# A change to a kernel

A Trainium2 kernel in raw Bass for eight cores. Each change is traced through the code before it is run; then its result is given, and at the end why.

## The inputs

From the reference program:

~~~python
D_MODEL = 1024
BATCH = 1
SEQ = 1024
DEPTH = 1
HEAD_DIM = 64
N_Q_HEADS = 8
N_KV_HEADS = 2
Q_PER_KV = N_Q_HEADS // N_KV_HEADS
ATTN_WIDTH = N_Q_HEADS * HEAD_DIM
KV_WIDTH = N_KV_HEADS * HEAD_DIM
WINDOW = 128
BLOCK = 128
N_BUCKETS = 32
MAX_DISTANCE = 128
CONV_WIDTH = D_MODEL - ATTN_WIDTH
CONV_GROUPS = 8
CONV_K = 3
IN_PROJ_WIDTH = ATTN_WIDTH + 2 * KV_WIDTH + 3 * CONV_WIDTH
D_FF = -(-8 * D_MODEL // (3 * 256)) * 256
N_MOD = 6
EPS = 1e-6
NEG_INF = -1e30
kernel_name = "hymba_swa_sink_shortconv_adaln_block"
_drawn_inputs = setup_inputs
def setup_inputs(seed: int = 0) -> dict:
    key = jax.random.key(seed)
    ks = jax.random.split(key, 20)
    f32 = jnp.float32
    n = lambda k, shape, scale: (jax.random.normal(k, shape, f32) * scale)
    return {
        "x": n(ks[0], (BATCH, SEQ, D_MODEL), 1.0),
        "c": n(ks[1], (BATCH, D_MODEL), 1.0),
        "rel_bias": n(ks[2], (N_BUCKETS, N_Q_HEADS), 0.5),
        "w_ada": n(ks[3], (DEPTH, D_MODEL, N_MOD * D_MODEL), D_MODEL ** -0.5),
        "b_ada": n(ks[4], (DEPTH, N_MOD * D_MODEL), 0.01),
        "g_norm1": 1.0 + n(ks[5], (DEPTH, D_MODEL), 0.02),
        "w_in": n(ks[6], (DEPTH, D_MODEL, IN_PROJ_WIDTH), D_MODEL ** -0.5),
        "sinks": n(ks[7], (DEPTH, N_Q_HEADS), 1.0),
        "conv_w": n(ks[8], (DEPTH, CONV_K, CONV_WIDTH), CONV_K ** -0.5),
        "g_attn_out": 1.0 + n(ks[9], (DEPTH, ATTN_WIDTH), 0.02),
        "g_conv_out": 1.0 + n(ks[10], (DEPTH, CONV_WIDTH), 0.02),
        "w_out": n(ks[11], (DEPTH, D_MODEL, D_MODEL), D_MODEL ** -0.5),
        "g_norm2": 1.0 + n(ks[12], (DEPTH, D_MODEL), 0.02),
        "w_gu": n(ks[13], (DEPTH, D_MODEL, 2 * D_FF), D_MODEL ** -0.5),
        "w_down": n(ks[14], (DEPTH, D_FF, D_MODEL), D_FF ** -0.5),
        "g_final": 1.0 + n(ks[15], (D_MODEL,), 0.02),
    }
def setup_inputs(seed=0):
    import zlib
    import numpy as np
    out = dict(_drawn_inputs(seed))
    spreads = {}
    factors = {'b_ada': 3.245,
     'g_norm1': 3.761,
     'sinks': 29.827,
     'g_attn_out': 69.672,
     'g_conv_out': 68.246,
     'g_norm2': 14.32,
     'g_final': 21.585}
    for name, (base, spread) in spreads.items():
        noise = np.random.default_rng([zlib.crc32(name.encode()), seed]).standard_normal(out[name].shape)
        drawn = base * np.exp(spread * noise) if base else spread * noise
        out[name] = __import__('jax').numpy.asarray(drawn.astype(out[name].dtype))
    for name, factor in factors.items():
        out[name] = (out[name] * factor).astype(out[name].dtype)
    return out
~~~

## The kernel

This version passes the check below. Parts that the changes do not touch are left out, as marked.

~~~python
from contextlib import ExitStack
import concourse.bass as bass
from concourse import mybir
CORES = 8
P = 128
SEQ = 1024
D = 1024
HEAD = 64
HQ = 8
HKV = 2
G = HQ // HKV
ATTN = HQ * HEAD
KVW = HKV * HEAD
CONV = D - ATTN
TAPS = 3
HALO = TAPS - 1
FF = 2816
BUCKETS = 32
WINDOW = 128
MAX_DISTANCE = 128
EPS = 1e-6
MASKED = -1e30
KC = D // P
HALF = 512
CC = CONV // P
AC = ATTN // P
FC = FF // P
FG = FF // (2 * P)
DIAGS = 2 * P
SHIFTS = 8
WINDOW_ROWS = P // 2 + SHIFTS
WINDOWS = DIAGS // SHIFTS - WINDOW_ROWS // SHIFTS + 1
TOK = 2 * P
TC = P + HALO
V_GN1, V_GN2 = 0, KC
V_GATTN = 2 * KC
V_GCONV = V_GATTN + AC
V_TAPS = V_GCONV + CC
V_BIAS = V_TAPS + TAPS * CC
V_SINK = V_BIAS + 6 * KC
V_SHIFT_BIAS, V_SCALE_BIAS, V_GATE_BIAS = V_BIAS, V_BIAS + 2 * KC, V_BIAS + 4 * KC
V_THERE = V_SINK + HQ
V_COLS = V_THERE + 2
SLOTS = 6
SLOT = KC * HALF
GATE_BESIDE = (0, 1)
GATES = [(2, 0), (2, 1), (5, 0), (5, 1)]
PAIRS = KC // 2
MOD_BLOCKS = 4
ORDER = [("mod", 0), ("mod", 1), ("mod", 2), ("kv",), ("q",), ("mod", 3)]
# ... lines 51 to 56 left out
N_CHUNKS = len(ORDER)
AT = {chunk: n for n, chunk in enumerate(ORDER)}
C_KV, C_Q = AT["kv",], AT["q",]
C_GU, C_LAST_MOD = AT["gu", 0], AT["mod", 2 * PAIRS - 1]
GU_AHEAD = 2
C_CONV = [AT["conv", n] for n in range(3)]
C_WO = [AT["wo", half] for half in range(2)]
WD_CHUNKS = [(half, first, (2,) * ((min(KC, FC - first)) // 2)) for half in range(2) for first in range(0, FC, KC)]
WD_CHUNKS[-1] = (*WD_CHUNKS[-1][:2], (2, 1, 1, 1, 1))
PARTS = [1] * N_CHUNKS
# ... lines 67 to 71 left out
PT = 2
PG = KC // PT
PLAIN = 1
PIECES = [(AT["gu", n], q * PARTS[AT["gu", n]] // PG, PT * q, PT) for n in range(FG) for q in range(PG)]
DOWN_FIRST = len(PIECES)
DOWN_PIECES = []
# ... lines 78 to 84 left out
DOWN_HALF = sum(piece[0] == 0 for piece in DOWN_PIECES)
GATE_PIECES = [next(_p for _p in range(DOWN_FIRST, len(PIECES)) if PIECES[_p][0] == AT["wd", _n]) for _n in GATE_BESIDE]
# ... lines 87 to 89 left out
HIGHS, LOWS = 6, 4
F32 = mybir.dt.float32
F32R = mybir.dt.float32r
ALU = mybir.AluOpType
ACT = mybir.ActivationFunctionType
AX = mybir.AxisListType
def hymba_block(nc, xs, cols, rowvecs, bias_tables, w_mod, w_gate, w_kv, w_q,
                w_conv, w_out, w_gu, w_down, out):
    ctx = ExitStack()
    with ctx:
        def sb(name, shape, dt=F32, stack=ctx):
            return stack.enter_context(nc.sbuf_tensor(name, shape, dt))
        def sem(name):
            return ctx.enter_context(nc.semaphore(name))
# ... lines 104 to 112 left out
        mod = sb("mod", [P, 2, 2, KC])
        sumsq = sb("sumsq", [P, 9])
        mean4 = sb("mean4", [P, 3])
        inv = sb("inv", [P, 6])
# ... lines 117 to 124 left out
        rden = sb("rden", [P, HKV, G])
        x1 = sb("x1", [P, D])
        h2 = sb("h2", [P, 2, KC, P], F32R)
        x1n = x2[:, 0, :]
        h2_full = x1n.rearrange("p (k n) -> p k n", n=P)
        with ExitStack() as fa:
            xT = sb("xT", [P, KC, TOK], F32, fa)
            hT = sb("hT", [P, KC, TOK], F32, fa)
            bias = sb("bias", [P, HQ, TOK], F32, fa)
            with ExitStack() as fx:
                xn = sb("xn", [P, 2, D], F32, fx)
# ... lines 136 to 148 left out
        with ExitStack() as fb:
            whi = sb("whi", [P, HIGHS, PT, HALF], F32R, fb)
            wlo = sb("wlo", [P, LOWS, PT, HALF], F32R, fb)
            act = sb("act", [P, 2, FC, P], F32R, fb)
            act_last = sb("act_last", [P, PLAIN, P], F32, fb)
            hid = sb("hid", [P, 2, 2 * P], F32, fb)
        x2g = x1n
        def flat(ap):
            return ap.rearrange("p a b -> p (a b)")
        stage = ring[:, SLOTS - 1, :]
        tables = stage[0:BUCKETS, 0:HQ + DIAGS]
        rtab = tables[:, 0:HQ]
        onehot = tables[:, HQ:HQ + DIAGS]
        windows = flat(mT[0:WINDOW_ROWS])[:, 0:WINDOWS * HQ]
        ps = ctx.enter_context(nc.psum_tensor("ps", [P, 8, HALF], F32))
        B_KV, B_Q, B_SCORES, B_CONV = 0, 1, (2, 4), (6, 7)
        B_PROBS, B_ATTN, B_RMS, B_G1, B_WO, B_X1T = (0, 2), 4, (5, 6), (0, 1), (2, 3), 4
        B_GAIN, B_WINDOWS, B_GU, B_HID, B_DOWN, B_G2 = 4, 7, (0, 1), (2, 3), (4, 5), (6, 7)
        B_COND, B_BIAS = 4, 6
        names = """cols_loaded rows_loaded table_loaded x_loaded
            c_loaded cond_spread condb_made
            const_made kz_cleared gain_spread gain_copied windows_made windows_copied bias_spread bias_copied bias_masked
            x_summed rooted mean_made x_scaled x_turned xT_copied
            gate_times gate_summed gate_dotted gate_column gate_spread mod_dotted mod_made gate_made h_made
            kv_done kv_copied q_done q_copied scores_done scores_read max_ready probs_ready den_ready probs_normed
            probs_turned pT_copied pv_done attn_squared attn_summed conv_done group_rooted
            c_copied conv_made conv_squared conv_summed m_attn_made m_conv_made
            out_done x1_made x1_inv x1_squared x1_scaled x1_turned h2_hi h2_lo
            w_hi w_lo piece_done silu_done hid_made hid_turned act_hi act_lo act_copied
            down_done x2_scaled x2_begun x2_made x2_squared x2_gained y_inv y_made y_made_v stored""".split()
        S = {n: sem(n) for n in names}
        loaded = [[sem(f"loaded{b}_{part}") for part in range(5)] for b in range(SLOTS)]
        def slot(n):
            return ring[:, n % SLOTS, :]
        def mod_block(i, b):
            return slot(AT["mod", i])[:, b * D:(b + 1) * D]
        def wait_loaded(engine, n, part=0):
            uses = sum(PARTS[m] > part for m in range(n % SLOTS, n + 1, SLOTS))
            engine.wait_ge(loaded[n % SLOTS][part], 16 * uses)
        block = ctx.enter_context(nc.Block())
        @block.sync
        def _(sp):
            def load(n, src, width, part=0, at=0):
                sp.dma_start(slot(n)[:, at:at + width], src).then_inc(loaded[n % SLOTS][part], 16)
            def block_of(src, at, width, tiles):
                return bass.AP(tensor=src.tensor, offset=src.offset + at * P * width, ap=[[tiles * width, P], [1, tiles * width]])
            def wait_slot(n):
                m = n - SLOTS
                if m == -1:
                    sp.wait_ge(S["windows_made"], 1)
                elif m >= 0 and ORDER[m][0] in ("gu", "wd"):
                    sp.wait_ge(S["w_lo"], sum(piece[0] <= m for piece in PIECES))
                elif m >= 0:
# ... lines 202 to 208 left out
                    elif kind == "wo":
                        sp.wait_ge(S["out_done"], which[0] + 1)
                    elif kind == "mod":
                        sp.wait_ge(S["mod_dotted"], MOD_BLOCKS * (which[0] + 1))
                    elif which[0] < 2:
                        sp.wait_ge(S["gate_summed"], MOD_BLOCKS * (which[0] + 1))
                    else:
                        sp.wait_ge(S["gate_dotted"], MOD_BLOCKS * (which[0] - 1))
            sp.dma_start(x2[:], xs).then_inc(S["x_loaded"], 16)
            for n, (kind, *which) in enumerate(ORDER):
# ... lines 219 to 223 left out
                elif kind == "wd":
                    half, first, tiles = WD_CHUNKS[which[0]]
                    at = 0
                    if which[0] in GATE_BESIDE:
                        wait_slot(n + 1)
                    for part, w in enumerate(tiles):
                        if which[0] in GATE_BESIDE:
                            load(n + 1, block_of(w_gate[ORDER[n + 1][1]], part, D, 1), D, part, part * D)
# ... lines 232 to 248 left out
            sp.wait_ge(S["y_made_v"], 1)
            sp.dma_start(out[:, HALF:D], x2g[:, HALF:D]).then_inc(S["stored"], 16)
            sp.wait_ge(S["stored"], 32)
        @block.gpsimd
        def _(pool):
# ... lines 254 to 260 left out
            def mask_bias():
                pool.wait_ge(S["bias_copied"], 1)
                pool.affine_select(out=bias[:, :, P:TOK], in_=bias[:, :, 0:P], compare_op=ALU.is_gt, fill=MASKED, base=P - 1,
                                   pattern=[[0, HQ], [-1, P]], channel_multiplier=-1)
                pool.drain()
                pool.affine_select(out=bias[:, :, 0:P], in_=bias[:, :, 0:P], compare_op=ALU.is_ge, fill=MASKED, base=1 - P,
                                   pattern=[[0, HQ], [1, P]], channel_multiplier=1).then_inc(S["bias_masked"], 1)
            mask_bias()
            pool.wait_ge(S["condb_made"], 1)
            for j in range(2):
                for b in range(MOD_BLOCKS):
                    chunk = AT["gate", j]
                    wait_loaded(pool, chunk, b)
                    w = slot(chunk)[:, b * D:(b + 1) * D]
                    pool.tensor_tensor(w, w, condb[:], ALU.mult).then_inc(S["gate_times"], 1)
            c_ = X2_PARTS[0]
            pool.wait_ge(S["x2_scaled"], 1)
            pool.tensor_tensor(x2g[:, c_], x2g[:, c_], x1[:, c_], ALU.add).then_inc(S["x2_begun"], 1)
            pool.wait_ge(S["x2_squared"], 1)
            pool.tensor_tensor(x2g[:, c_], x2g[:, c_], row[:, 2, c_], ALU.mult).then_inc(S["x2_gained"], 1)
        @block.scalar
        def _(a):
            def take_root(n, src, width, part):
                a.activation(root[:, n:n + 1], src, ACT.Sqrt, scale=4.0 / width, bias=part).then_inc(S["rooted"], 1)
            a.dma_start(condb[0:1, :], rowvecs[:, D:2 * D]).then_inc(S["c_loaded"], 16)
            a.dma_start(tables, bias_tables).then_inc(S["table_loaded"], 16)
# ... lines 287 to 299 left out
            for t in range(2):
                a.wait_ge(S["x_turned"], t + 1)
                a.activation(xT[:, :, t * P:(t + 1) * P], ps[:, 2 * t:2 * t + 2, :].rearrange("p b (k n) -> p (b k) n", n=P),
                             ACT.Copy).then_inc(S["xT_copied"], 1)
            def make_gate(sub, half, bank):
                a.wait_ge(S["gate_spread"], 2 * sub + half + 1)
                a.activation(row[:, sub, half * HALF:(half + 1) * HALF], ps[:, bank, :], ACT.Copy).then_inc(S["gate_made"], 1)
            a.wait_ge(S["windows_made"], 1)
            a.activation(windows, ps[0:WINDOW_ROWS, B_WINDOWS, 0:WINDOWS * HQ], ACT.Copy).then_inc(S["windows_copied"], 1)
            a.wait_ge(S["gain_spread"], 1)
            a.activation(row[:, 2, :], flat(ps[:, B_GAIN:B_GAIN + 2, :]), ACT.Copy).then_inc(S["gain_copied"], 1)
            a.drain()
            def make_h(pair):
                a.wait_ge(S["mod_made"], pair + 1)
                for k in (2 * pair, 2 * pair + 1):
                    a.activation(hT[:, k, :], xT[:, k, :], ACT.Identity, scale=mod[:, 0, 1, k:k + 1],
                                 bias=mod[:, 0, 0, k:k + 1]).then_inc(S["h_made"], 1)
            make_h(0)
            a.wait_ge(S["bias_spread"], 1)
            a.activation(bias[:, :, 0:P].rearrange("p h (b s) -> p h b s", s=SHIFTS),
                         flat(ps[:, B_BIAS:B_BIAS + 2, :]).rearrange("p (s b h) -> p h b s", s=SHIFTS, h=HQ), ACT.Copy).then_inc(S["bias_copied"], 1)
            for pair in range(1, PAIRS):
                make_h(pair)
            a.wait_ge(S["kz_cleared"], 1)
            a.wait_ge(S["kv_done"], 1)
            for kv in range(HKV):
                r = slice(kv * HEAD, (kv + 1) * HEAD)
                a.activation(kz[r, kv, :], ps[r, B_KV, 0:TOK], ACT.Copy)
            a.activation(vtok[:].rearrange("p t n -> p (t n)"), ps[:, B_KV, TOK:2 * TOK], ACT.Copy).then_inc(S["kv_copied"], 1)
            a.wait_ge(S["q_done"], 1)
            a.activation(qT[:].rearrange("p j n -> p (j n)"), ps[:, B_Q, :], ACT.Copy).then_inc(S["q_copied"], 1)
            def exps(kv):
                a.wait_ge(S["max_ready"], kv + 1)
                for g in range(G):
                    a.activation(s[:, kv, g, :], s[:, kv, g, :], ACT.Exp, bias=negmax[:, kv, g:g + 1],
                                 accum_out=psums[:, kv, g:g + 1])
                a.activation(esink[:, kv, :], sinkarg[:, kv, :], ACT.Exp).then_inc(S["probs_ready"], 1)
            def normalise(kv):
                a.wait_ge(S["den_ready"], kv + 1)
                for g in range(G):
                    ins = a.activation(s[:, kv, g, :], s[:, kv, g, :], ACT.Copy, scale=rden[:, kv, g:g + 1])
                ins.then_inc(S["probs_normed"], 1)
            def copy_c(i):
                a.wait_ge(S["conv_done"], i + 1)
                if i >= 2:
                    a.wait_ge(S["conv_made"], i - 1)
                a.activation(gate_c[:, i % 2, :], ps[:, B_CONV[i % 2], 0:TC], ACT.Copy).then_inc(S["c_copied"], 1)
            def copy_pT(kv):
                a.wait_ge(S["probs_turned"], kv + 1)
                b = B_PROBS[kv]
                a.activation(pT[:, kv].rearrange("p c g q -> p (c g q)"), ps[:, b:b + 2, :].rearrange("p c n -> p (c n)"),
                             ACT.Copy).then_inc(S["pT_copied"], 1)
            def square_conv(i):
                a.wait_ge(S["conv_made"], i + 1)
                a.activation(sq[:, AC + i, :], conv[:, i, :], ACT.Square).then_inc(S["conv_squared"], 1)
            def sum_gate(j, b):
                a.wait_ge(S["gate_times"], MOD_BLOCKS * j + b + 1)
                w = slot(AT["gate", j])[:, b * D:(b + 1) * D]
                a.activation(w, w, ACT.Copy, accum_out=raw[:, 2 * PAIRS + j, b:b + 1]).then_inc(S["gate_summed"], 1)
            exps(0)
            exps(1)
# ... lines 361 to 375 left out
            a.activation(sq[:, 0:AC, :].rearrange("p j n -> p (j n)"), ps[:, B_ATTN, :], ACT.Square).then_inc(S["attn_squared"], 1)
            def root_group(n):
                a.wait_ge(S[("attn_summed", "conv_summed")[n]], 1)
                a.activation(norm[:, n, 0, :], ps[:, B_RMS[n], 0:P], ACT.Sqrt, scale=4.0 / (ATTN, CONV)[n], bias=mean4[:, 0:1]).then_inc(S["group_rooted"], 1)
            square_conv(2)
            root_group(0)
            sum_gate(0, 3)
            sum_gate(1, 0)
            copy_c(3)
            square_conv(3)
            sum_gate(1, 1)
            root_group(1)
            sum_gate(1, 2)
            sum_gate(1, 3)
            make_gate(0, 0, B_G1[0])
            make_gate(0, 1, B_G1[1])
            for half in range(2):
                a.wait_ge(S["x1_made"], half + 1)
                a.activation(x1T[:, 4 * half:4 * half + 4, :].rearrange("p k n -> p (k n)"), x1[:, half * HALF:(half + 1) * HALF], ACT.Square,
                             accum_out=sumsq[:, 2 + half:3 + half]).then_inc(S["x1_squared"], 1)
            a.drain()
            a.wait_ge(S["mean_made"], 1)
            take_root(2, sumsq[:, 3:4], D, mean4[:, 1:2])
            a.wait_ge(S["x1_inv"], 1)
            for half in range(2):
                c_ = slice(half * HALF, (half + 1) * HALF)
                a.activation(x1n[:, c_], x1[:, c_], ACT.Copy, scale=inv[:, 2:3]).then_inc(S["x1_scaled"], 1)
            def make_h2(g):
                pair = slice(2 * g, 2 * g + 2)
                a.wait_ge(S["x1_turned"], g // 2 + 1)
                a.wait_ge(S["mod_made"], PAIRS + g + 1)
                for k in (2 * g, 2 * g + 1):
                    a.activation(h2_full[:, k, :], ps[:, B_X1T + k // 4, (k % 4) * P:(k % 4 + 1) * P], ACT.Identity,
                                 scale=mod[:, 1, 1, k:k + 1], bias=mod[:, 1, 0, k:k + 1])
                a.drain()
                a.activation(h2[:, 0, pair, :], h2_full[:, pair, :], ACT.Copy).then_inc(S["h2_hi"], 1)
            def high(p):
                chunk, part, first, tiles = PIECES[p]
                wait_loaded(a, chunk, part)
                if p >= HIGHS:
                    a.wait_ge(S["piece_done"], p - HIGHS + 1)
                a.activation(whi[:, p % HIGHS, 0:tiles, :].rearrange("p k n -> p (k n)"),
                             slot(chunk)[:, first * HALF:(first + tiles) * HALF], ACT.Copy).then_inc(S["w_hi"], 1)
            def silu(n):
                a.wait_ge(S["piece_done"], PG * (n + 1))
                if n >= 2:
                    a.wait_ge(S["hid_turned"], n - 1)
                a.activation(hid[:, n % 2, :], ps[:, B_GU[n % 2], 0:2 * P], ACT.Silu).then_inc(S["silu_done"], 1)
            def act_high(n):
                a.wait_ge(S["hid_turned"], n + 1)
                a.activation(act[:, 0, 2 * n:2 * n + 2, :].rearrange("p k n -> p (k n)"), ps[:, B_HID[n % 2], 0:2 * P], ACT.Copy).then_inc(S["act_hi"], 1)
            make_h2(0)
            make_h2(1)
            high(0)
            make_h2(2)
            high(1)
            high(2)
            make_h2(3)
            high(3)
            for n in range(FG):
                for q in range(PG):
                    if n >= 1:
                        high(PG * n + q)
                if n >= 1:
                    silu(n - 1)
                if n >= 2:
                    act_high(n - 2)
            high(DOWN_FIRST)
            high(DOWN_FIRST + 1)
            silu(FG - 1)
            act_high(FG - 2)
            high(DOWN_FIRST + 2)
            high(DOWN_FIRST + 3)
            a.wait_ge(S["hid_turned"], FG)
            a.activation(act_last[:].rearrange("p k n -> p (k n)"), ps[:, B_HID[(FG - 1) % 2], (2 - PLAIN) * P:2 * P], ACT.Copy).then_inc(S["act_copied"], 1)
            act_high(FG - 1)
            def square_x2(n):
                if n == 0:
                    a.wait_ge(S["x2_begun"], 1)
                else:
                    a.wait_ge(S["x2_made"], n)
                c_ = X2_PARTS[n]
                a.activation(flat(ps[:, B_GU[0]:B_GU[1] + 1, :])[:, c_], x2g[:, c_], ACT.Square,
                             accum_out=sumsq[:, X2_SUMS + n:X2_SUMS + n + 1]).then_inc(S["x2_squared"], 1)
            for p in range(DOWN_FIRST + 4, len(PIECES)):
                high(p)
                if p - MOD_BLOCKS - 1 in GATE_PIECES:
                    half = GATE_PIECES.index(p - MOD_BLOCKS - 1)
                    make_gate(1, half, B_G2[half])
                if p == X2_EARLY + 2 * LOWS - 2:
# ... lines 466 to 473 left out
            a.wait_ge(S["y_inv"], 1)
            a.activation(x2g[:, 0:HALF], x2g[:, 0:HALF], ACT.Copy, scale=inv[:, 3:4]).then_inc(S["y_made"], 1)
            a.wait_ge(S["y_made"], 1)
            a.dma_start(out[:, 0:HALF], x2g[:, 0:HALF]).then_inc(S["stored"], 16)
        @block.vector
        def _(v):
            def inv_sqrt(n, dst, src, width, part, done=None):
                m4, g, w = (nwt[:, i:i + 1] for i in range(3))
                v.tensor_scalar(m4, src, -4.0 / width, part, ALU.mult, ALU.subtract)
                v.wait_ge(S["rooted"], n + 1)
                v.reciprocal(g, root[:, n:n + 1])
                v.drain()
                v.scalar_tensor_tensor(w, g, m4, g, ALU.mult, ALU.mult)
                v.drain()
                ins = v.scalar_tensor_tensor(dst, w, 3.0, g, ALU.add, ALU.mult)
                if done is not None:
                    ins.then_inc(done, 1)
                v.drain()
            v.wait_ge(S["const_made"], 1)
            for t in range(2):
                v.wait_ge(S["x_summed"], t + 1)
                inv_sqrt(t, inv[:, t:t + 1], sumsq[:, t:t + 1], D, mean4[:, 0:1])
                v.tensor_scalar(xn[:, t, :], x2[:, t, :], inv[:, t:t + 1], None, ALU.mult).then_inc(S["x_scaled"], 1)
            def dot(i, b):
                wait_loaded(v, AT["mod", i], b)
                w = mod_block(i, b)
                v.scalar_tensor_tensor(w, w, 1.0, condb[:], ALU.mult, ALU.mult, accum_out=raw[:, i, b:b + 1]).then_inc(S["mod_dotted"], 1)
            def finish_pair(sub, pair):
                i = sub * PAIRS + pair
                v.drain()
                for t in range(2):
                    k = 2 * pair + t
                    b, gain = V_SCALE_BIAS + sub * KC + k, (V_GN1, V_GN2)[sub] + k
                    v.scalar_tensor_tensor(mod[:, sub, 1, k:k + 1], raw[:, i, 2 * t:2 * t + 1], col[:, b:b + 1], col[:, gain:gain + 1], ALU.add, ALU.mult)
                b = V_SHIFT_BIAS + sub * KC + 2 * pair
                v.tensor_tensor(mod[:, sub, 0, 2 * pair:2 * pair + 2], raw[:, i, 1::2], col[:, b:b + 2], ALU.add).then_inc(S["mod_made"], 1)
            def dot_gate(j, b):
                chunk = AT["gate", j]
                wait_loaded(v, chunk, b)
                w = slot(chunk)[:, b * D:(b + 1) * D]
                v.scalar_tensor_tensor(w, w, 1.0, condb[:], ALU.mult, ALU.mult,
                                       accum_out=raw[:, 2 * PAIRS + j, b:b + 1]).then_inc(S["gate_dotted"], 1)
            def finish_gate(j):
                sub, half = divmod(j, 2)
                b = V_GATE_BIAS + sub * KC + 4 * half
                if sub == 0:
                    v.wait_ge(S["gate_summed"], MOD_BLOCKS * (j + 1))
                v.drain()
                v.tensor_tensor(gate[:, sub, 4 * half:4 * half + 4], raw[:, 2 * PAIRS + j, :], col[:, b:b + 4], ALU.add).then_inc(S["gate_column"], 1)
            def make_pair(sub, pair):
                for b in range(MOD_BLOCKS):
                    dot(sub * PAIRS + pair, b)
                finish_pair(sub, pair)
# ... lines 527 to 538 left out
            def softmax(kv):
# ... lines 540 to 542 left out
                v.scalar_tensor_tensor(s[:, kv], ps[:, b:b + 2, :].rearrange("p b (g k) -> p (b g) k", g=2), HEAD ** -0.5,
                                       bias[:, heads, ::-1], ALU.mult, ALU.add).then_inc(S["scores_read"], 1)
                v.drain()
                v.tensor_reduce(top[:, kv, :], s[:, kv], AX.X, ALU.max)
# ... lines 547 to 549 left out
                v.tensor_tensor(sinkarg[:, kv, :], negmax[:, kv, :], col[:, V_SINK + kv * G:V_SINK + (kv + 1) * G],
                                ALU.add).then_inc(S["max_ready"], 1)
            def denominators(kv):
                v.wait_ge(S["probs_ready"], kv + 1)
                v.tensor_tensor(rden[:, kv, :], psums[:, kv, :], esink[:, kv, :], ALU.add)
                v.drain()
                v.reciprocal(rden[:, kv, :], rden[:, kv, :]).then_inc(S["den_ready"], 1)
            def gated_conv(i):
# ... lines 558 to 560 left out
                v.drain()
                v.tensor_scalar(uu[:, 0:HALO], uu[:, 0:HALO], col[:, V_THERE:V_THERE + 1], None, ALU.mult)
                v.drain()
                tap = V_TAPS + i
                v.tensor_scalar(yy, uu[:, 0:P], col[:, tap:tap + 1], None, ALU.mult)
                for j in range(1, TAPS):
                    v.drain()
                    v.scalar_tensor_tensor(yy, uu[:, j:j + P], col[:, tap + j * CC:tap + j * CC + 1], yy, ALU.mult, ALU.add)
                v.drain()
                v.tensor_tensor(conv[:, i, :], bank[:, 2 * TC:2 * TC + P], yy, ALU.mult).then_inc(S["conv_made"], 1)
            softmax(0)
            softmax(1)
# ... lines 573 to 576 left out
            def group_norm(n, width):
                root_, m4, g, w = (norm[:, n, i, :] for i in range(4))
                v.wait_ge(S["group_rooted"], n + 1)
                v.tensor_scalar(m4, ps[:, B_RMS[n], 0:P], -4.0 / width, mean4[:, 0:1], ALU.mult, ALU.subtract)
                v.reciprocal(g, root_)
                v.drain()
                v.tensor_tensor(w, g, g, ALU.mult)
                v.drain()
                v.tensor_tensor(w, w, m4, ALU.mult)
                v.drain()
                v.scalar_tensor_tensor(w, w, 3.0, g, ALU.add, ALU.mult)
                v.drain()
                return w
            def merge_attn():
                w = group_norm(0, ATTN)
                for j in range(AC):
                    ins = v.scalar_tensor_tensor(mT[:, j, :], ps[:, B_ATTN, j * P:(j + 1) * P], col[:, V_GATTN + j:V_GATTN + j + 1], w, ALU.mult, ALU.mult)
                ins.then_inc(S["m_attn_made"], 1)
            def merge_conv():
                w = group_norm(1, CONV)
                for i in range(CC):
                    ins = v.scalar_tensor_tensor(mT[:, AC + i, :], conv[:, i, :], col[:, V_GCONV + i:V_GCONV + i + 1], w, ALU.mult, ALU.mult)
                ins.then_inc(S["m_conv_made"], 1)
            gated_conv(2)
            merge_attn()
            finish_gate(0)
            gated_conv(3)
            merge_conv()
            make_pair(1, 0)
            finish_gate(1)
            for half in range(2):
                c_ = slice(half * HALF, (half + 1) * HALF)
                v.wait_ge(S["gate_made"], half + 1)
                v.wait_ge(S["out_done"], half + 1)
                v.tensor_tensor(x1[:, c_], ps[:, B_WO[half], :], row[:, 0, c_], ALU.mult)
                v.drain()
                v.tensor_tensor(x1[:, c_], x1[:, c_], x2[:, 1, c_], ALU.add).then_inc(S["x1_made"], 1)
                if half == 0:
                    make_pair(1, 1)
            v.wait_ge(S["x1_squared"], 1)
            v.tensor_scalar(mean4[:, 1:2], sumsq[:, 2:3], 4.0 / D, 4 * EPS, ALU.mult, ALU.add).then_inc(S["mean_made"], 1)
            v.drain()
            v.wait_ge(S["x1_squared"], 2)
            inv_sqrt(2, inv[:, 2:3], sumsq[:, 3:4], D, mean4[:, 1:2], S["x1_inv"])
            def low_h2(g):
                v.wait_ge(S["h2_hi"], g + 1)
                k = slice(2 * g, 2 * g + 2)
                v.tensor_tensor(h2[:, 1, k, :], h2_full[:, k, :], h2[:, 0, k, :], ALU.subtract).then_inc(S["h2_lo"], 1)
            def low(p):
                chunk, part, first, tiles = PIECES[p]
                v.wait_ge(S["w_hi"], p + 1)
                if p >= LOWS:
                    v.wait_ge(S["piece_done"], p - LOWS + 1)
                v.tensor_tensor(wlo[:, p % LOWS, 0:tiles, :].rearrange("p k n -> p (k n)"),
                                slot(chunk)[:, first * HALF:(first + tiles) * HALF],
                                whi[:, p % HIGHS, 0:tiles, :].rearrange("p k n -> p (k n)"), ALU.subtract).then_inc(S["w_lo"], 1)
            make_pair(1, 2)
            low_h2(0)
            low_h2(1)
            low(0)
            low_h2(2)
            low(1)
            make_pair(1, 3)
            low(2)
            low_h2(3)
            low(3)
            def hidden(n):
                v.wait_ge(S["silu_done"], n + 1)
                v.tensor_tensor(hid[:, n % 2, :], ps[:, B_GU[n % 2], 2 * P:4 * P], hid[:, n % 2, :], ALU.mult).then_inc(S["hid_made"], 1)
            def act_low(n):
                v.wait_ge(S["act_hi"], n + 1)
                v.tensor_tensor(act[:, 1, 2 * n:2 * n + 2, :].rearrange("p k n -> p (k n)"), ps[:, B_HID[n % 2], 0:2 * P],
                                act[:, 0, 2 * n:2 * n + 2, :].rearrange("p k n -> p (k n)"), ALU.subtract).then_inc(S["act_lo"], 1)
            for n in range(FG):
                for q in range(PG if n >= 1 else 0):
                    low(PG * n + q)
                if n >= 1:
                    hidden(n - 1)
                if n >= 2:
                    act_low(n - 2)
            def low_down(p):
                for half in range(2):
                    b = p - GATE_PIECES[half]
                    if 0 <= b < MOD_BLOCKS:
                        dot_gate(2 + half, b)
                        if b == MOD_BLOCKS - 1:
                            finish_gate(2 + half)
                low(p)
            low_down(DOWN_FIRST)
# ... lines 666 to 670 left out
            def scale_x2(n):
                c_ = X2_PARTS[n]
                if n == 0:
                    v.wait_ge(S["piece_done"], DOWN_FIRST + DOWN_HALF)
                else:
                    v.wait_ge(S["down_done"], 1)
                v.wait_ge(S["gate_made"], 3 + (n > 0))
                return v.tensor_tensor(x2g[:, c_], flat(ps[:, B_DOWN[0]:B_DOWN[1] + 1, :])[:, c_], row[:, 1, c_], ALU.mult)
            def add_x1(n):
                c_ = X2_PARTS[n]
                v.tensor_tensor(x2g[:, c_], x2g[:, c_], x1[:, c_], ALU.add).then_inc(S["x2_made"], 1)
            for p in range(DOWN_FIRST + 3, len(PIECES)):
                low_down(p)
# ... lines 684 to 690 left out
            v.wait_ge(S["x2_squared"], 1)
            v.tensor_scalar(mean4[:, 2:3], sumsq[:, X2_SUMS:X2_SUMS + 1], 4.0 / D, 4 * EPS, ALU.mult, ALU.add)
            v.drain()
            v.wait_ge(S["x2_squared"], 2)
            v.scalar_tensor_tensor(mean4[:, 2:3], sumsq[:, X2_SUMS + 1:X2_SUMS + 2], 4.0 / D, mean4[:, 2:3], ALU.mult, ALU.add).then_inc(S["mean_made"], 1)
            v.drain()
            v.wait_ge(S["x2_squared"], 3)
            inv_sqrt(3, inv[:, 3:4], sumsq[:, X2_SUMS + 2:X2_SUMS + 3], D, mean4[:, 2:3], S["y_inv"])
            v.scalar_tensor_tensor(x2g[:, HALF:D], x2g[:, HALF:D], inv[:, 3:4], row[:, 2, HALF:D], ALU.mult, ALU.mult).then_inc(S["y_made_v"], 1)
        @block.tensor
        def _(pe):
# ... lines 702 to 706 left out
            def spread_gate(j, bank):
                sub, half = divmod(j, 2)
                pe.wait_ge(S["gate_column"], j + 1)
                for m in range(4):
                    k = 4 * half + m
                    ins = pe.matmul(ps[:, bank, m * P:(m + 1) * P], gate[:, sub, k:k + 1].to_broadcast([P, P]), ident[:], start=True, stop=True)
                ins.then_inc(S["gate_spread"], 1)
# ... lines 714 to 739 left out
            def add_kv(k):
                pe.wait_ge(S["h_made"], k + 1)
                ends = dict(stop=k == KC - 1, skip_group_check=True)
                pe.matmul(ps[:, B_KV, 0:TOK], kv[:, 0, k, :], hT[:, k, :], start=k == 0, **ends)
                for t in range(2):
                    ins = pe.matmul(ps[:, B_KV, TOK + t * KVW:TOK + (t + 1) * KVW], hT[:, k, t * P:(t + 1) * P], kv[:, 1, k, :], start=False, **ends)
                return ins
            def add_q(k):
                for j in range(AC):
                    ins = pe.matmul(ps[:, B_Q, j * P:(j + 1) * P], wq[:, j, k, :], hT[:, k, P:TOK], start=k == 0 and j == 0, stop=k == KC - 1, skip_group_check=True)
                return ins
# ... lines 751 to 773 left out
            def turn_probs(kv_):
                pe.wait_ge(S["probs_normed"], kv_ + 1)
                for c_ in range(2):
                    for g in range(G):
                        ins = pe.transpose(ps[:, B_PROBS[kv_] + c_, g * P:(g + 1) * P], s[:, kv_, g, c_ * P:(c_ + 1) * P], ident[:])
                ins.then_inc(S["probs_turned"], 1)
            def pv(kv_):
                pe.wait_ge(S["pT_copied"], kv_ + 1)
                for c_ in range(2):
                    ins = pe.matmul(ps[kv_ * HEAD:(kv_ + 1) * HEAD, B_ATTN, :], vtok[:, c_, kv_ * HEAD:(kv_ + 1) * HEAD],
                                    pT[:, kv_, c_].rearrange("p g q -> p (g q)"), start=c_ == 0, stop=c_ == 1)
                ins.then_inc(S["pv_done"], 1)
            pe.wait_ge(S["kv_copied"], 1)
# ... lines 787 to 803 left out
            for j in range(AC):
                ins = pe.matmul(ps[:, B_RMS[0], 0:P], ones[:], sq[:, j, :], start=j == 0, stop=j == AC - 1)
            ins.then_inc(S["attn_summed"], 1)
            conv_tile(3, 1, 3)
            pe.wait_ge(S["conv_squared"], CC)
            for i in range(CC):
                ins = pe.matmul(ps[:, B_RMS[1], 0:P], ones[:], sq[:, AC + i, :], start=i == 0, stop=i == CC - 1)
            ins.then_inc(S["conv_summed"], 1)
            def project(half, first, last):
                wait_loaded(pe, C_WO[half])
                w = slot(C_WO[half]).rearrange("p (k n) -> p k n", k=KC)
                for m in range(first, last):
                    ins = pe.matmul(ps[:, B_WO[half], :], mT[:, m, :], w[:, m, :], start=m == 0, stop=m == KC - 1)
                return ins
            pe.wait_ge(S["m_attn_made"], 1)
            project(0, 0, AC)
            spread_gate(0, B_G1[0])
            pe.wait_ge(S["m_conv_made"], 1)
            project(0, AC, KC).then_inc(S["out_done"], 1)
            project(1, 0, AC)
            spread_gate(1, B_G1[1])
            project(1, AC, KC).then_inc(S["out_done"], 1)
            for k in range(KC):
                if k % 4 == 0:
                    pe.wait_ge(S["x1_scaled"], k // 4 + 1)
                ins = pe.transpose(ps[:, B_X1T + k // 4, (k % 4) * P:(k % 4 + 1) * P], x1n[:, k * P:(k + 1) * P], ident[:])
                if k % 4 == 3:
                    ins.then_inc(S["x1_turned"], 1)
            def high_products(p, bank, lhs, first_tile, tiles, start):
                pe.wait_ge(S["w_hi"], p + 1)
                for q in range(tiles):
                    for m in range(2):
                        pe.matmul(ps[:, bank, :], lhs[:, m, first_tile + q, :], whi[:, p % HIGHS, q, :], start=start and q == 0 and m == 0, stop=False)
            def low_products(p, bank, lhs, first_tile, tiles, stop):
                pe.wait_ge(S["w_lo"], p + 1)
                for q in range(tiles):
                    ins = pe.matmul(ps[:, bank, :], lhs[:, 0, first_tile + q, :], wlo[:, p % LOWS, q, :], start=False, stop=stop and q == tiles - 1)
                ins.then_inc(S["piece_done"], 1)
            def turn_hidden(n):
                pe.wait_ge(S["hid_made"], n + 1)
                if n >= 2:
                    pe.wait_ge(S["act_lo"], n - 1)
                for q in range(2):
                    ins = pe.transpose(ps[:, B_HID[n % 2], q * P:(q + 1) * P], hid[:, n % 2, q * P:(q + 1) * P], ident[:])
                ins.then_inc(S["hid_turned"], 1)
            for n in range(FG):
                if n >= 2:
                    pe.wait_ge(S["hid_made"], n - 1)
                for q in range(PG + 1):
                    if n == 0 and q < PG:
                        pe.wait_ge(S["h2_lo"], q + 1)
                    if q < PG:
                        high_products(PG * n + q, B_GU[n % 2], h2, PT * q, PT, q == 0)
                    if q >= 1:
                        low_products(PG * n + q - 1, B_GU[n % 2], h2, PT * (q - 1), PT, q == PG)
                if n >= 1:
                    turn_hidden(n - 1)
            def low_down(n):
                half, first, tiles = DOWN_PIECES[n]
                low_products(DOWN_FIRST + n, B_DOWN[half], act, first, tiles, half == 0 and first + tiles == FC)
            for n, (half, first, tiles) in enumerate(DOWN_PIECES):
                if n == 1:
                    turn_hidden(FG - 1)
                if DOWN_FIRST + n - MOD_BLOCKS in GATE_PIECES:
                    late = GATE_PIECES.index(DOWN_FIRST + n - MOD_BLOCKS)
                    spread_gate(2 + late, B_G2[late])
                if half == 0:
                    pe.wait_ge(S["act_lo"], (first + tiles) // 2)
                high_products(DOWN_FIRST + n, B_DOWN[half], act, first, tiles, first == 0)
                if n >= 1:
                    low_down(n - 1)
            def plain_down(q):
                wait_loaded(pe, N_CHUNKS - 1, PARTS[N_CHUNKS - 1] - PLAIN + q)
                at = (FC - PLAIN - WD_CHUNKS[-1][1] + q) * HALF
                return pe.matmul(ps[:, B_DOWN[1], :], act_last[:, q, :], slot(N_CHUNKS - 1)[:, at:at + HALF], start=False, stop=q == PLAIN - 1)
            pe.wait_ge(S["act_copied"], 1)
            low_down(len(DOWN_PIECES) - 1)
            plain_down(0).then_inc(S["down_done"], 1)
def bucket_diagonals():
    import math
    import numpy as np
    table = np.zeros((BUCKETS, DIAGS), np.float32)
    exact = BUCKETS // 2
    for i in range(DIAGS):
        dist = (i + 1) % WINDOW
        b = dist if dist < exact else min(
            exact + int(math.log(dist / exact) / math.log(MAX_DISTANCE / exact) * (BUCKETS - exact)), BUCKETS - 1)
        table[b, i] = 1.0
    return table
def kernel(x, c, rel_bias, w_ada, b_ada, g_norm1, w_in, sinks, conv_w, g_attn_out, g_conv_out, w_out,
# ... lines 894 to 896 left out
    from concourse.bass_utils import run_bass_kernel_spmd
    def tiles(w):
        return w.reshape(-1, P, w.shape[1]).transpose(1, 0, 2)
    def vec(a):
        return a.reshape(-1, P).T
# ... lines 902 to 904 left out
    def in_parts(a, *chunk):
        return a.reshape(P, PARTS[AT[chunk]], -1).transpose(1, 0, 2).reshape(P, -1)
    def mod_pair(sub, pair):
        return np.concatenate([w_ada[:, v * D + k * P:v * D + (k + 1) * P].T for k in (2 * pair, 2 * pair + 1) for v in (3 * sub + 1, 3 * sub)], axis=1)
    mods = np.stack([in_parts(mod_pair(sub, pair), "mod", PAIRS * sub + pair) for sub in range(2) for pair in range(PAIRS)])
    gates = np.stack([in_parts(np.concatenate([w_ada[:, v * D + k * P:v * D + (k + 1) * P].T for k in range(4 * h, 4 * h + 4)], axis=1), "gate", j)
                      for j, (v, h) in enumerate(GATES)])
    def column_tiles(w):
        return w.reshape(KC, P, -1, P).transpose(1, 2, 0, 3).reshape(P, -1)
# ... lines 914 to 922 left out
    for half, first, widths in WD_CHUNKS:
# ... lines 924 to 945 left out
    for core in range(CORES):
        there = core > 0
        own = {
            "xs": np.ascontiguousarray(blocks[core:core + 2].transpose(1, 0, 2)),
            "cols": np.concatenate([cols, np.tile(np.array([[float(there), 0.0 if there else MASKED]], np.float32), (P, 1))], axis=1),
# ... lines 951 to 955 left out
    args = [nc.dram_tensor(name, maps[0][name].shape, F32, kind="ExternalInput").ap() for name in order]
    out = nc.dram_tensor("out", (P, D), F32, kind="ExternalOutput").ap()
# ... lines 958 to 961 left out
~~~

## The check

Each version is built for the chip and then run in the instruction-level simulator with its race detector on. The run must end, and the outputs must be finite and agree with the reference within bounds. A version can fail by a data race, a semaphore race, a deadlock, NaN or inf, wrong values, a read of memory that it has not written, or a refusal by the build. The simulator fills memory that was never written with NaN and refuses most reads of bytes that still belong to an earlier tile.

## Change 1, to the kernel above

~~~diff
--- before.py
+++ after.py
@@ -173,7 +173,7 @@
             kv_done kv_copied q_done q_copied scores_done scores_read max_ready probs_ready den_ready probs_normed
             probs_turned pT_copied pv_done attn_squared attn_summed conv_done group_rooted
             c_copied conv_made conv_squared conv_summed m_attn_made m_conv_made
-            out_done x1_made x1_inv x1_squared x1_scaled x1_turned h2_hi h2_lo
+            out_done x1_made x1_inv x1_begun x1_squared x1_scaled x1_turned h2_hi h2_lo
             w_hi w_lo piece_done silu_done hid_made hid_turned act_hi act_lo act_copied
             down_done x2_scaled x2_begun x2_made x2_squared x2_gained y_inv y_made y_made_v stored""".split()
         S = {n: sem(n) for n in names}
@@ -397,18 +397,13 @@
             a.wait_ge(S["mean_made"], 1)
             take_root(2, sumsq[:, 3:4], D, mean4[:, 1:2])
             a.wait_ge(S["x1_inv"], 1)
-            for half in range(2):
-                c_ = slice(half * HALF, (half + 1) * HALF)
-                a.activation(x1n[:, c_], x1[:, c_], ACT.Copy, scale=inv[:, 2:3]).then_inc(S["x1_scaled"], 1)
+            a.activation(x1n[:, HALF:D], x1[:, HALF:D], ACT.Copy, scale=inv[:, 2:3]).then_inc(S["x1_scaled"], 1)
             def make_h2(g):
-                pair = slice(2 * g, 2 * g + 2)
                 a.wait_ge(S["x1_turned"], g // 2 + 1)
                 a.wait_ge(S["mod_made"], PAIRS + g + 1)
                 for k in (2 * g, 2 * g + 1):
-                    a.activation(h2_full[:, k, :], ps[:, B_X1T + k // 4, (k % 4) * P:(k % 4 + 1) * P], ACT.Identity,
-                                 scale=mod[:, 1, 1, k:k + 1], bias=mod[:, 1, 0, k:k + 1])
-                a.drain()
-                a.activation(h2[:, 0, pair, :], h2_full[:, pair, :], ACT.Copy).then_inc(S["h2_hi"], 1)
+                    a.activation(h2[:, 0, k, :], ps[:, B_X1T + k // 4, (k % 4) * P:(k % 4 + 1) * P], ACT.Identity,
+                                 scale=mod[:, 1, 1, k:k + 1], bias=mod[:, 1, 0, k:k + 1]).then_inc(S["h2_hi"], 1)
             def high(p):
                 chunk, part, first, tiles = PIECES[p]
                 wait_loaded(a, chunk, part)
@@ -425,13 +420,13 @@
                 a.wait_ge(S["hid_turned"], n + 1)
                 a.activation(act[:, 0, 2 * n:2 * n + 2, :].rearrange("p k n -> p (k n)"), ps[:, B_HID[n % 2], 0:2 * P], ACT.Copy).then_inc(S["act_hi"], 1)
             make_h2(0)
+            high(0)
             make_h2(1)
-            high(0)
+            high(1)
             make_h2(2)
-            high(1)
             high(2)
+            high(3)
             make_h2(3)
-            high(3)
             for n in range(FG):
                 for q in range(PG):
                     if n >= 1:
@@ -613,14 +608,22 @@
                 v.tensor_tensor(x1[:, c_], x1[:, c_], x2[:, 1, c_], ALU.add).then_inc(S["x1_made"], 1)
                 if half == 0:
                     make_pair(1, 1)
+                    dot(PAIRS + 2, 0)
+                    dot(PAIRS + 2, 1)
             v.wait_ge(S["x1_squared"], 1)
             v.tensor_scalar(mean4[:, 1:2], sumsq[:, 2:3], 4.0 / D, 4 * EPS, ALU.mult, ALU.add).then_inc(S["mean_made"], 1)
             v.drain()
             v.wait_ge(S["x1_squared"], 2)
             inv_sqrt(2, inv[:, 2:3], sumsq[:, 3:4], D, mean4[:, 1:2], S["x1_inv"])
+            v.tensor_scalar(x1n[:, 0:HALF], x1[:, 0:HALF], inv[:, 2:3], None, ALU.mult).then_inc(S["x1_begun"], 1)
             def low_h2(g):
-                v.wait_ge(S["h2_hi"], g + 1)
                 k = slice(2 * g, 2 * g + 2)
+                v.wait_ge(S["x1_turned"], g // 2 + 1)
+                for t in (2 * g, 2 * g + 1):
+                    v.tensor_scalar(h2_full[:, t, :], ps[:, B_X1T + t // 4, (t % 4) * P:(t % 4 + 1) * P], mod[:, 1, 1, t:t + 1], mod[:, 1, 0, t:t + 1],
+                                    ALU.mult, ALU.add)
+                v.drain()
+                v.wait_ge(S["h2_hi"], 2 * g + 2)
                 v.tensor_tensor(h2[:, 1, k, :], h2_full[:, k, :], h2[:, 0, k, :], ALU.subtract).then_inc(S["h2_lo"], 1)
             def low(p):
                 chunk, part, first, tiles = PIECES[p]
@@ -630,14 +633,21 @@
                 v.tensor_tensor(wlo[:, p % LOWS, 0:tiles, :].rearrange("p k n -> p (k n)"),
                                 slot(chunk)[:, first * HALF:(first + tiles) * HALF],
                                 whi[:, p % HIGHS, 0:tiles, :].rearrange("p k n -> p (k n)"), ALU.subtract).then_inc(S["w_lo"], 1)
-            make_pair(1, 2)
+            dot(PAIRS + 2, 2)
             low_h2(0)
             low_h2(1)
+            dot(PAIRS + 2, 3)
+            finish_pair(1, 2)
             low(0)
+            v.drain()
             low_h2(2)
+            dot(PAIRS + 3, 0)
             low(1)
-            make_pair(1, 3)
+            for b in range(1, MOD_BLOCKS):
+                dot(PAIRS + 3, b)
+            finish_pair(1, 3)
             low(2)
+            v.drain()
             low_h2(3)
             low(3)
             def hidden(n):
@@ -825,14 +835,16 @@
             project(1, AC, KC).then_inc(S["out_done"], 1)
             for k in range(KC):
                 if k % 4 == 0:
-                    pe.wait_ge(S["x1_scaled"], k // 4 + 1)
+                    pe.wait_ge(S[("x1_begun", "x1_scaled")[k // 4]], 1)
                 ins = pe.transpose(ps[:, B_X1T + k // 4, (k % 4) * P:(k % 4 + 1) * P], x1n[:, k * P:(k + 1) * P], ident[:])
                 if k % 4 == 3:
                     ins.then_inc(S["x1_turned"], 1)
             def high_products(p, bank, lhs, first_tile, tiles, start):
                 pe.wait_ge(S["w_hi"], p + 1)
-                for q in range(tiles):
-                    for m in range(2):
+                for m in range(2):
+                    if p < PG:
+                        pe.wait_ge(S[("h2_hi", "h2_lo")[m]], (2 - m) * (p + 1))
+                    for q in range(tiles):
                         pe.matmul(ps[:, bank, :], lhs[:, m, first_tile + q, :], whi[:, p % HIGHS, q, :], start=start and q == 0 and m == 0, stop=False)
             def low_products(p, bank, lhs, first_tile, tiles, stop):
                 pe.wait_ge(S["w_lo"], p + 1)
@@ -850,8 +862,6 @@
                 if n >= 2:
                     pe.wait_ge(S["hid_made"], n - 1)
                 for q in range(PG + 1):
-                    if n == 0 and q < PG:
-                        pe.wait_ge(S["h2_lo"], q + 1)
                     if q < PG:
                         high_products(PG * n + q, B_GU[n % 2], h2, PT * q, PT, q == 0)
                     if q >= 1:
~~~

### Trace

1. Hunks in order.
- Names: adds `x1_begun`.
- Scalar: `x1n[:, HALF:D]` is now the only half scaled there, so `x1_scaled` ends at 1. `make_h2` writes `h2[:, 0, k, :]` straight from PSUM banks 4 and 5, with `h2_hi` rising once per k (8 in all). `high(0..3)` are interleaved differently with `make_h2`.
- Vector: two dots of mod chunk 6 move ahead. `x1n[:, 0:HALF]` is scaled here (`x1_begun`). `low_h2` computes `h2_full` from banks 4 and 5. The remaining dots are spread out and drains are added.
- Tensor: transposes wait on `x1_begun` or `x1_scaled`. `high_products` runs m outside q and carries the `h2_hi`/`h2_lo` waits, and the wait in the n loop is gone.

2. The x1n halves. The vector engine writes columns 0:512 after `inv_sqrt(2, ...)`, whose last line is `v.drain()`, so `inv[:, 2:3]` is settled. `x1` was written by the same engine, with several drains since. These bytes are `x2[:, 0, :]`. The printed earlier readers are the vector's own `xn` scaling and the summing that `x_summed` reports, for which the vector waited; the summing lines themselves are left out. The scalar half follows `x1_inv`. Transposes k = 0..3 read columns 0:512 after `x1_begun` ≥ 1, and k = 4..7 read 512:1024 after `x1_scaled` ≥ 1. Each semaphore has one printed increment and the wait asks for 1, so both waits are met.

3. `h2_full` is a view of `x1n`. Could the vector overwrite columns the PE has yet to transpose? `low_h2(0)` writes k = 0,1 and `low_h2(1)` k = 2,3 after `v.wait_ge(S["x1_turned"], g // 2 + 1)` = 1, raised on transpose k = 3. Groups 2 and 3 wait for 2, raised on k = 7. Matmuls complete in order, by the Trainium skill's TensorE page, so each half has been read in full. The scalar engine no longer touches `h2_full`.

4. Semaphore values of h2. `make_h2(g)` takes `h2_hi` from 2g to 2g+2. `low_h2(g)` waits for 2g+2: 2, 4, 6, 8. `high_products` with p = 0..3 waits `(2 - m) * (p + 1)`: m = 0 gives 2, 4, 6, 8 on `h2_hi`; m = 1 gives 1, 2, 3, 4 on `h2_lo`. For p ≥ 4 the PE queue has already passed the last waits, and down pieces start at `DOWN_FIRST`, far above 4. `low_products(p)` reads only `lhs[:, 0, ...]`, covered by the m = 0 wait of an earlier p. The start flag still falls on the first matmul issued, m = 0 and q = 0, so no partial sum in the bank is cleared later.

5. `mod` before use by the vector. `low_h2(0)` and `low_h2(1)` use pairs 0 and 1, made before the x1 halves finish; the half 1 `v.drain()` and later drains lie between. For group 2: `finish_pair(1, 2)`, `low(0)`, `v.drain()`, `low_h2(2)`. For group 3: `finish_pair(1, 3)`, `low(2)`, `v.drain()`, `low_h2(3)`. The new `v.drain()` calls are what closes the vector's own read after write. `finish_pair` itself begins with a drain after the last dot, so the split dots' `raw` columns are complete. Inside `low_h2`, a drain separates the `h2_full` writes from the subtraction.

6. Can the new interleaving lock? Scalar order: h0, high0, h1, high1, h2, high2, high3, h3. Vector order: dot(6,2), low_h2(0), low_h2(1), dot(6,3), finish 2, low(0), low_h2(2), dot(7,0), low(1), other dots, finish 3, low(2), low_h2(3), low(3).
- `make_h2(2)` waits `mod_made` 7 from finish 2, which needs only h1.
- `low(0)` needs `w_hi` 1, from high0, already earlier.
- `low(1)` needs 2, from high1, which stands ahead of h2.
- `make_h2(3)` waits `mod_made` 8, after `low(1)`. `low(2)` needs `w_hi` 3 from high2, which stands before h3.
- `high(0..3)` wait on loads only (HIGHS is 6), and `low(0..3)` need no `piece_done` (LOWS is 4).

No cycle shows.

7. The early dots of mod chunk 6 need parts 0 and 1 loaded before x1 half 1. ORDER's middle and part of `wait_slot` are left out. The printed releases are `windows_made`, `w_lo`, `out_done`, `mod_dotted` for earlier mods, `gate_summed` and `gate_dotted`. `out_done` 2 needs the PE, `wo`, the m tiles and `gate_column` 2; `finish_gate(1)` precedes these dots. `mod_dotted` 24 is reached in `make_pair(1, 1)` just before them. `out_done` 2, `mod_dotted` 24 and `gate_summed` do not wait on x1 half 1. Dots still run in ascending i, so the counts 28 and 32 keep their meaning.

8. Buffers of the second stack. `high(0)` now writes `whi`, which may lie over first-stack bytes, ahead of `make_h2(1)`. It still follows the wait on `x1_turned` ≥ 1, which comes after every attention and projection matmul on the PE queue. The scalar engine's own earlier writes precede it on its queue, behind an `a.drain()`. `wlo` is still written only after `w_hi`.

9. PSUM reuse. Transposes k < 4 write bank 4, last read by `merge_attn` (PE passed `m_attn_made`) and by the attention squares (`attn_squared`, ahead of `attn_summed` through the printed chain). Bank 5 was `B_RMS[0]`, read by `root_group(0)` and `group_norm(0)`, both before `m_attn_made`. PE writes to bank 5 while bank 4 is being read touch different banks.

10. Now the two readers. `make_h2(0)` and `make_h2(1)` read bank 4 on the scalar engine, and `low_h2(0)` reads bank 4 on the vector engine. Both wait for `x1_turned` 1, the scalar engine also for `mod_made` 5 or 6, raised before `low_h2(0)`, and the `h2_hi` wait comes after the vector's PSUM reads. So scalar and vector reads of one bank, all four quadrants, are unordered; the same holds for bank 5. The Trainium skill's PSUM page says that on silicon read against read in one bank × quadrant raises a collision. Does the check here meet it? Both accesses are reads and no bytes change, so a detector of conflicting accesses has no write to report. One that models bank conflicts between readers would report it. The printed lines do not settle which. This stays the one open hazard.

11. Operands and values. `tensor_scalar` from PSUM with two fp32 [P, 1] scalars into SBUF has one PSUM input, which that PSUM page permits. The scalar engine writes F32R as it did before. The hi part rounds the scalar engine's affine and the lo part subtracts it from the vector's affine. The two differ only at fp32 rounding, so hi + lo still equals the vector's value closely.

12. Weighing. Memory orders, counts and legality all close. The riskiest new access is `low_h2` writing `h2_full` over `x1n`, closed by the `x1_turned` wait. The simultaneous reads of banks 4 and 5 are the only possible fault, as a bank conflict. The forecast is a pass, with a data race as the alternative.

Verdict before the run: it passes the check (chance of passing: 66 in 100).

### Result

The version failed with a data race.

~~~text
PsumBankConflict: PSUM bank conflict (core 0): Activation READ(ps) and the earlier DVE READ(ps) both use PSUM bank 4, partitions 0-31, and nothing orders them: the earlier instruction is DVE instruction #126 and engine Activation is only synchronized with DVE instructions through #123.
Prior Instruction I-876 : DVE TensorScalarPtr out=[dt.float32@x2_set+128:[[2048, 128], [1, 128]]] in=[dt.float32@ps_set+2176:[[4096, 128], [1, 128]], dt.float32@mod_set+25:[[32, 128], [1, 1]], dt.float32@mod_set+17:[[32, 128], [1, 1]]] op0=AluOpType.mult reverse0=False op1=AluOpType.add reverse1=False apply_transpose=False is_tensor_scalar_addr=False is_scalar_tensor_tensor=False is_tensor_tensor_scan=False negate_second_output=False 
Current Instruction I-354 : ACT Activation wait:S[mod_made]>=5 out=[dt.float32r@h2_set:[[2048, 128], [1, 128]]] in=[dt.float32@ps_set+2048:[[4096, 128], [1, 128]], dt.float32@mod_set+16:[[32, 128], [1, 1]], dt.float32@mod_set+24:[[32, 128], [1, 1]], 0] func=ActivationFunctionType.Identity  update:S[h2_hi]++1
~~~

## Trying a fix

Step 10 found this. DVE #126 is `low_h2(0)`'s k = 1 read; Activation I-354 is `make_h2(0)`'s k = 0 read, synchronized only through #123. Repair must order `low_h2(0)` after `make_h2(1)` too, since both use bank 4, and treat bank 5 likewise.

~~~diff
--- before.py
+++ after.py
@@ -620,9 +620,9 @@
                 k = slice(2 * g, 2 * g + 2)
                 v.wait_ge(S["x1_turned"], g // 2 + 1)
+                v.wait_ge(S["h2_hi"], (4, 4, 6, 8)[g])
                 for t in (2 * g, 2 * g + 1):
                     v.tensor_scalar(h2_full[:, t, :], ps[:, B_X1T + t // 4, (t % 4) * P:(t % 4 + 1) * P], mod[:, 1, 1, t:t + 1], mod[:, 1, 0, t:t + 1],
                                     ALU.mult, ALU.add)
                 v.drain()
-                v.wait_ge(S["h2_hi"], 2 * g + 2)
                 v.tensor_tensor(h2[:, 1, k, :], h2_full[:, k, :], h2[:, 0, k, :], ALU.subtract).then_inc(S["h2_lo"], 1)
             def low(p):
~~~

Both bank 4 groups are read by the scalar engine before the vector starts. In bank 5, 6 orders `low_h2(2)` after `make_h2(2)`; `make_h2(3)` waits for `mod_made` 8, raised after `low_h2(2)` and a drain; 8 covers `low_h2(3)`. Waiting for 4 early adds no cycle, because `make_h2(0)`, `high(0)` and `make_h2(1)` wait for nothing that `low_h2(0)` or later vector work makes. The hidden load order and faults masked by the first stop remain the risk. Chance of passing: 87 in 100.

The patched version passed the check.

The pass confirms the orders in the simulator; the patched version was not run on a chip. The patch cures the fault and keeps the vector's affine. "Repair must order `low_h2(0)` after `make_h2(1)`" overstates it: either order serves, so `make_h2(1)` could instead wait for `h2_lo` 1. Given up are the overlap of the two engines' reads in each bank, and an `h2_lo` 1 that needed only `make_h2(0)`.

## Why change 1 failed

The deciding rule is on the Trainium skill's PSUM page: two engines may not use one bank and quadrant at once, two reads included. Before the change `make_h2` alone read the transposes' results in these banks, and `low_h2` read only SBUF. A chip would be harmed if the reads overlap: that page measured the collision error and wrong data for scalar and vector reads. This kernel was not run on a chip.

The trace in hindsight. Step 10 found the right pair, bank and missing order, then weakened it: "a detector of conflicting accesses has no write to report". It allowed for a detector that models conflicts between readers, but left open which kind the check has. The result shows that the check reports such a conflict, as a data race. Step 10 itself cited the page's read-against-read rule, so two unordered readers were reason enough to forecast a failure. Step 12 then ranked this below a pass, and its "Memory orders, counts and legality all close" is false for these two reads.

Step 9 is right that the transposes and a reader of the other bank "touch different banks"; it covers only the PE against that reader, not two readers of one bank.

Step 4 says that `low_products(p)` is covered by the m = 0 wait "of an earlier p". That is false: an earlier p waits for too small a count. The m = 0 wait of `high_products` for the same p, earlier on the PE queue, covers it. The counts in steps 4 and 6 are right, and the patched version keeps them: it moves the `h2_hi` wait ahead of the PSUM reads and raises only the first value, from 2 to 4.

To carry over. When a change makes a second engine read or write a PSUM bank that another engine also uses, check that waits order the two wherever they share a bank and quadrant, even if both only read and their columns differ.
